# A change to a kernel

A Trainium2 kernel in Tile. Each change is traced through the code before it is run; then its result is given, and at the end why.

## The inputs

From the reference program:

~~~python
D_MODEL = 1024
BATCH = 1
SEQ = 128
DEPTH = 1
DEC_BATCH = 1
DEC_SEQ = 512
PAST_LEN = 128
F32 = jnp.float32
GRID_W = 64
DA_HEADS = 4
DA_HEAD_DIM = 64
DA_WIDTH = DA_HEADS * 2 * DA_HEAD_DIM
ROPE_PAIRS_PER_AXIS = DA_HEAD_DIM // 4
ROPE_BASE = 10000.0
Q_BLOCK = 128
RW_HEADS = 8
RW_HEAD_DIM = 64
RW_WIDTH = RW_HEADS * RW_HEAD_DIM
DECAY_LORA = 64
AAA_LORA = 64
GATE_LORA = 128
RW_COLS = 3 * RW_WIDTH + DECAY_LORA + AAA_LORA + GATE_LORA
RW_LNX_EPS = 64e-5
N_IN = 3 * DA_WIDTH + RW_COLS + 2 * D_MODEL
D_FF = 2816
CONV_W = 3
LN_EPS = 1e-5
ALPHA = (2.0 * DEPTH) ** 0.25
BETA = (8.0 * DEPTH) ** -0.25
kernel_name = 'hybrid_diffattn_birwkv7_prefix_dit_step'
_drawn_inputs = setup_inputs
def setup_inputs(seed: int = 0) -> dict:
    key = jax.random.key(seed)
    ks = iter(jax.random.split(key, 48))
    def nrm(shape, scale):
        return scale * jax.random.normal(next(ks), shape, F32)
    L = DEPTH
    D = D_MODEL
    return {
        'x_prompt': nrm((BATCH, SEQ, D), 1.0),
        'x_sample': nrm((DEC_BATCH, DEC_SEQ, D), 1.0),
        'cache_k': nrm((DEC_BATCH, L, PAST_LEN, DA_HEADS, 2, DA_HEAD_DIM), 1.0),
        'cache_v': nrm((DEC_BATCH, L, PAST_LEN, DA_HEADS, 2 * DA_HEAD_DIM), 1.0),
        'state_rwkv': nrm((DEC_BATCH, L, 2, RW_HEADS, RW_HEAD_DIM, RW_HEAD_DIM), 0.1),
        'c': nrm((DEC_BATCH, D), 1.0),
        'c_ctx': nrm((D,), 1.0),
        'w_ada': nrm((L, D, 6 * D), D ** -0.5),
        'b_ada': nrm((L, 6 * D), 0.02),
        'w_in': nrm((L, D, N_IN), D ** -0.5),
        'rw_mu': jax.random.uniform(next(ks), (L, 2, RW_COLS), F32, 0.0, 0.5),
        'rw_w0': nrm((L, 2, RW_WIDTH), 0.5),
        'rw_w_up': nrm((L, 2, DECAY_LORA, RW_WIDTH), 0.5 * DECAY_LORA ** -0.5),
        'rw_a0': nrm((L, 2, RW_WIDTH), 0.3),
        'rw_a_up': nrm((L, 2, AAA_LORA, RW_WIDTH), AAA_LORA ** -0.5),
        'rw_g_up': nrm((L, GATE_LORA, RW_WIDTH), GATE_LORA ** -0.5),
        'rw_k_k': 0.85 + nrm((L, RW_WIDTH), 0.05),
        'rw_k_a': 1.0 + nrm((L, RW_WIDTH), 0.05),
        'rw_r_k': nrm((L, RW_HEADS, RW_HEAD_DIM), 0.1),
        'rw_lnx_g': 1.0 + nrm((L, RW_WIDTH), 0.05),
        'rw_lnx_b': nrm((L, RW_WIDTH), 0.02),
        'da_lambda': nrm((L, 4, DA_HEAD_DIM), 0.1),
        'da_subln_g': 1.0 + nrm((L, 2 * DA_HEAD_DIM), 0.05),
        'w_o_attn': nrm((L, DA_WIDTH, D), DA_WIDTH ** -0.5),
        'w_o_rwkv': nrm((L, RW_WIDTH, D), RW_WIDTH ** -0.5),
        'w_out': nrm((L, D, D), BETA * D ** -0.5),
        'ln1_g': 1.0 + nrm((L, D), 0.05),
        'ln1_b': nrm((L, D), 0.02),
        'w_up': nrm((L, D, 2 * D_FF), D ** -0.5),
        'conv_w': nrm((L, CONV_W, D_FF), CONV_W ** -0.5),
        'conv_b': nrm((L, D_FF), 0.02),
        'w_down': nrm((L, D_FF, D), BETA * D_FF ** -0.5),
        'ln2_g': 1.0 + nrm((L, D), 0.05),
        'ln2_b': nrm((L, D), 0.02),
    }
def setup_inputs(seed=0):
    import zlib
    import numpy as np
    out = dict(_drawn_inputs(seed))
    spreads = {}
    factors = {'state_rwkv': 8.0,
     'rw_lnx_g': 8.0,
     'rw_lnx_b': 48.707,
     'da_lambda': 2.856,
     'da_subln_g': 8.0,
     'ln1_b': 2.996,
     'conv_b': 8.0,
     'ln2_b': 2.844}
    for name, (base, spread) in spreads.items():
        noise = np.random.default_rng([zlib.crc32(name.encode()), seed]).standard_normal(out[name].shape)
        drawn = base * np.exp(spread * noise) if base else spread * noise
        out[name] = __import__('jax').numpy.asarray(drawn.astype(out[name].dtype))
    for name, factor in factors.items():
        out[name] = (out[name] * factor).astype(out[name].dtype)
    return out
~~~

## The kernel

This version passes the check below. Parts that the changes do not touch are left out, as marked.

~~~python
import math
from contextlib import ExitStack
import numpy as np
import concourse.bass as bass
import concourse.tile as tile
from concourse import mybir
from concourse.masks import make_identity
from concourse._compat import with_exitstack
F32 = mybir.dt.float32
F32R = mybir.dt.float32r
AF = mybir.ActivationFunctionType
ALU = mybir.AluOpType
AX = mybir.AxisListType
PSUM = bass.MemoryType.PSUM
P = 128
TP, TS, T = 128, 512, 640
D = 1024
KB = D // P
DFF = 2816
# ... lines 20 to 25 left out
NCH = 10
CH = 64
# ... lines 28 to 41 left out
UPB = 1
# ... lines 43 to 60 left out
def tile_layer(ctx, tc, x_prompt, x_sample, cache_k, cache_v, state_rwkv, c, c_ctx, w_ada, b_ada, w_in,
# ... lines 62 to 66 left out
    def chain(prev, bi):
        if prev is not None:
            tc.add_manual_dep(bi.ins, prev.ins.name,
# ... lines 70 to 72 left out
    const = ctx.enter_context(tc.tile_pool(name="const", bufs=1))
    wpool = ctx.enter_context(tc.tile_pool(name="wpool", bufs=2))
    psD = ctx.enter_context(tc.tile_pool(name="psD", bufs=2, space=PSUM))
    ident = const.tile([P, P], F32, name="ident")
# ... lines 77 to 100 left out
        ps = pool.tile([P, 512], F32, name="ps_v", **kw)
# ... lines 102 to 109 left out
    def ada_steps(c0, n, load, ps, small):
        prev = [None]
        wd = n // 4
        bank = [ps]
        def step(kb):
            wa = load(w_ada[kb * P:(kb + 1) * P, c0:c0 + n])
            if bank[0] is None:
                bank[0] = psD.tile([P, 512], F32, name="ps_d")
            elif callable(bank[0]):
                bank[0] = bank[0]()
            ps = bank[0]
            for j in range(4):
                prev[0] = chain(prev[0], nc.tensor.matmul(ps[32 * j:32 * j + 32, 0:wd], s32[:, kb, :], wa[:, j * wd:(j + 1) * wd],
                                start=kb == 0, stop=kb == KB - 1))
# ... lines 124 to 149 left out
    def load_w(src, kb, ncol=P, lo_eng=None, pin=lambda i: i):
# ... lines 151 to 162 left out
    def pq(bi):
        if order[0]:
            order[1] = chain(order[1], bi)
        return bi
    def dense(*args):
        for _ in dense_steps(*args):
            pass
    def dense_steps(slabs, kb, xh, xl, evac, extra=0, new=None):
        pss = [None, None]
        for s0, n, wh, wl in slabs:
            for hf in range(2):
                sl = slice(hf * (HALF + extra), extra + (hf + 1) * HALF)
# ... lines 175 to 177 left out
                for k in range(n):
                    g = s0 + k
                    for z, (w, x) in enumerate(((wh, xh), (wh, xl), (wl, xh))):
                        pq(nc.tensor.matmul(pd, w[:, k, :], x[:, g, sl], start=g == 0 and z == 0, stop=g == kb - 1 and z == 2))
                        if k < n - 1 or z < 2 or s0 + n < kb:
                            yield 1
                if s0 + n == kb:
                    evac(hf, pd)
                    yield 1
    def split(hi, lo, src, lo_eng=None):
        nc.scalar.copy(out=hi, in_=src)
        (lo_eng or nc.vector).tensor_tensor(out=lo, in0=src, in1=hi.bitcast(F32), op=ALU.subtract)
# ... lines 190 to 199 left out
    hpool = h_ctx.enter_context(tc.tile_pool(name="hpool", bufs=1, side="right"))
    hh = hpool.tile([P, KB, 2 + T], F32R, name="hh")
    hl = hpool.tile([P, KB, 2 + T], F32R, name="hl")
    def project_in(w, evac, scale=1.0, new=None):
        def ev(hf, pd):
            if hf == 0:
                ev.bs = const.tile([P, 2], F32, name="bs", tag="bs", bufs=2)
                nc.vector.tensor_scalar(out=ev.bs, in0=pd[:, 0:2], scalar1=scale, scalar2=None, op0=ALU.mult)
                evac(slice(0, TP), pd[:, 2:2 + TP], ev.bs[:, 0:1])
                evac(slice(TP, HALF), pd[:, 2 + TP:2 + HALF], ev.bs[:, 1:2])
            else:
                evac(slice(HALF, T), pd, ev.bs[:, 1:2])
        yield from dense_steps(w, KB, hh, hl, ev, 2, new)
    W_RW = 1536
    psR = mixin.enter_context(tc.tile_pool(name="psR", bufs=1, space=PSUM))
    def bank(pool, tag, bufs=1):
        return pool.tile([P, 512], F32, name="ps_" + tag, tag=tag, bufs=bufs)
    cb = mixin.enter_context(tc.tile_pool(name="cb", bufs=1))
    mk = cb.tile([P, 2, P], F32, name="mk")
    nc.sync.dma_start(out=mk, in_=masks.rearrange("d p n -> p d n"))
    bl = cb.tile([P, 2, P], F32, name="bl")
    nc.sync.dma_start(out=bl, in_=blocks.rearrange("d p n -> p d n"))
    bones, cmat = bl[:, 0, :], bl[:, 1, :]
    scm = cb.tile([P, NCH, 65], mybir.dt.bfloat16, name="scm")
    nc.gpsimd.memset(scm, 1.0)
    nc.gpsimd.memset(scm[:, :, 0:1], 0.0)
    raw = [cb.tile([P, 644], F32, name=f"raw{i}") for i in range(2)]
    for rt in raw:
# ... lines 228 to 233 stand in the diff
        shb = sp.tile([P, 512], F32, name="shb")
        sh = sp.tile([P, KB, 32], F32, name="sh")
        shh, shl = (sp.tile([P, KB, 32], F32R, name=n_) for n_ in ("shh", "shl"))
        v0 = load_vecs(vecs0, 256, sp, nc.scalar)
        wfh, wfl = (sp.tile([P, KB, 4, P], F32R, name=n_) for n_ in ("wfh", "wfl"))
        wab = [sp.tile([P, KB, 256], F32, name=f"wa{q}") for q in range(6)]
        def load_first(b, blk):
            for s0 in (0, SLAB):
                ws = wst[2 * (b % 2) + s0 // SLAB]
                nc.sync.dma_start(out=ws, in_=w_in[s0 * P:(s0 + SLAB) * P, W_RW + blk * P:W_RW + (blk + 1) * P].rearrange("(k p) n -> p k n", p=P))
# ... lines 244 to 248 left out
        def ada1(ps, was, turned, dst, bias):
            n = len(was)
            prev = None
            for q, wa in enumerate(was):
                for k in range(4):
                    for j in range(4):
                        kb = 4 * (j // 2) + k
                        prev = chain(prev, pq(nc.tensor.matmul(ps[32 * j:32 * j + 32, q * P:(q + 1) * P], s32[:, kb, :],
                                     wa[:, kb, (j % 2) * P:(j % 2 + 1) * P], start=k == 0, stop=k == 3)))
            adas = sp.tile([P, n * P], F32, name="adas", tag=f"adas{n}", bufs=2 if n == 1 else 1)
            nc.scalar.copy(out=adas, in_=ps[:, 0:n * P])
            for q in range(n):
                pq(nc.tensor.transpose(out=turned[:, q * P:(q + 1) * P], in_=adas[:, q * P:(q + 1) * P], identity=ident))
            mt = turned.rearrange("p (q y j r) -> p y q j r", y=2, j=2, r=32)
            d4, b4 = dst.rearrange("p (q j) v -> p q j v", j=2), bias.rearrange("p (q j) -> p q j", j=2)
            for q in range(n):
                nc.vector.tensor_tensor(out=d4[:, q], in0=mt[:, 0, q, :, 0:2], in1=b4[:, q].unsqueeze(2).broadcast_to([P, 2, 2]), op=ALU.add)
                nc.vector.tensor_tensor(out=d4[:, q], in0=mt[:, 1, q, :, 0:2], in1=d4[:, q], op=ALU.add)
        def first_dense(b, pss, kbs):
            for hf in range(2):
                sl = slice(2 + hf * HALF, 2 + (hf + 1) * HALF)
                for kb in kbs:
                    for z, (w, x) in enumerate(((wfh, hh), (wfh, hl), (wfl, hh))):
                        pq(nc.tensor.matmul(pss[hf][:, 0:HALF], w[:, kb, b, :], x[:, kb, sl], start=kb == 0 and z == 0, stop=kb == KB - 1 and z == 2))
# ... lines 273 to 276 left out
        cv = vec("cc", 0, 16)
        nc.scalar.activation(out=sil, in_=cv, func=AF.Tanh, scale=0.5)
# ... lines 279 to 282 left out
        pss = [[psD.tile([P, 512], F32, name="ps_d") for _ in range(2)], [bank(psR, "m", 2) for _ in range(2)]]
        for q in range(4):
# ... lines 285 to 290 left out
            for k2 in range(2):
                kb = 2 * q + k2
                px, pe = bank(psR, "ch", 2), ps[:, (2 + k2) * P:(3 + k2) * P]
                for b in range(5):
                    pq(nc.tensor.transpose(out=px[:, b * P:(b + 1) * P] if b < 4 else pe, in_=xt[:, b, k2 * P:(k2 + 1) * P], identity=ident))
                for o, n, src, v in ((0, P, px[:, 0:P], 0), (P, 3 * P, px[:, P:4 * P], 1), (4 * P, P, pe, 1)):
                    hi, lo = (x[:, kb, 2 + o:2 + o + n] for x in (hh, hl))
# ... lines 298 to 309 left out
        ps, ps2 = (psS.tile([P, 512], F32, name="ps_ada", tag="ada") for _ in range(2))
# ... lines 311 to 315 left out
        ps = psS.tile([P, 512], F32, name="ps_ada", tag="ada")
# ... lines 317 to 321 left out
        nc.scalar.copy(out=shb[0:32, :], in_=ps[0:32, :])
        ps = psS.tile([P, 512], F32, name="ps_ada", tag="ada")
# ... lines 324 to 344 left out
    def token_shift(blk, out, pool, first=None, new=None):
# ... lines 346 to 352 left out
        elif first > 1:
            ps = firsts[first - 2]
            for v, cols, src in ((0, slice(0, TP), ps[0][:, 0:TP]), (1, slice(TP, HALF), ps[0][:, TP:HALF]), (1, slice(HALF, T), ps[1][:, 0:HALF])):
                evac(cols, src, bias0[:, first, v:v + 1])
        tmp = pool.tile([P, 650], F32, name="shtmp", tag="f", bufs=FB)[:, 0:642]
        nc.scalar.activation(out=tmp, in_=rt[:, 1:643], func=AF.Copy, scale=cmu[:, blk:blk + 1])
# ... lines 359 to 370 left out
    def pull(n):
        for _ in range(n):
            if next(flow[0], None) is None:
                while later:
                    later.pop(0)[1]()
                return False
            for x in later:
                x[0] -= 1
            while later and later[0][0] <= 0:
                later.pop(0)[1]()
        return True
    def side(n=1):
        while sides and n:
            n -= 1
            if next(sides[0], None) is None:
                del sides[0]
    def need(i, key):
        while key not in R[i] and pull(1):
            pass
    order[0] = True
    rwctx = ExitStack()
    FB = 8
    rp = rwctx.enter_context(tc.tile_pool(name="rp", bufs=1, reuse_waits="tile"))
    def ft(name, w=T):
        return rp.tile([P, 650], F32, name=name, tag="f", bufs=FB)[:, 0:w]
    lwf = ft("lwf")
    for _ in token_shift(12, lwf, rp, 0):
        pass
    nc.scalar.activation(out=lwf[0:64, :], in_=lwf[0:64, :], func=AF.Tanh)
    for x, o in ((xw, 0), (xa, 64)):
        here, there = slice(o, o + 64), slice(64 - o, 128 - o)
        nc.scalar.copy(out=x[here, :], in_=lwf[here, :])
        nc.vector.tensor_copy(out=x[there, :], in_=x[here, :])
        nc.vector.tensor_tensor(out=lw[here, :], in0=lwf[here, :], in1=x[here, :].bitcast(F32), op=ALU.subtract)
    for _ in token_shift(13, sg, rp, 1):
        pass
    nc.scalar.activation(out=sg, in_=sg, func=AF.Tanh, scale=0.5)
    nc.vector.tensor_scalar(out=sg, in0=sg, scalar1=0.5, scalar2=0.5, op0=ALU.mult, op1=ALU.add)
    R = [dict() for _ in range(4)]
    def rw_a(i):
        cs = slice(i * P, (i + 1) * P)
        upw = cb.tile([P, 2, P], F32, name="upw", tag="upw", bufs=1)
        nc.sync.dma_start(out=upw[0:64], in_=rw_w_up[:, :, cs].rearrange("d k n -> k d n"))
        nc.sync.dma_start(out=upw[64:128], in_=rw_a_up[:, :, cs].rearrange("d k n -> k d n"))
        ups_ = rp.tile([P, 2, 2, P], F32R, name="ups", tag="ups", bufs=UPB)
        for z, o in ((0, 0), (1, 64)):
# ... lines 417 to 430 stand in the diff
        yield from token_shift(8 + i, v, rp, None, newx())
        R[i].update(v_in=1)
    def rsqrt_heads(x, op, floor):
        ps = bank(psR, "m", 2)
        for b in range(5):
            pq(nc.tensor.matmul(ps[:, 2 * b:2 * b + 2], x[:, b * P:(b + 1) * P], bones[:, 0:P:64], start=True, stop=True))
        rn = rp.tile([P, 5, 2], F32, name="rn", tag="rn", bufs=2)
        nc.vector.tensor_scalar(out=rn, in0=ps[:, 0:10].rearrange("p (b e) -> p b e", e=2), scalar1=floor, scalar2=None, op0=op)
        for b0, b1 in RNB:
            nc.gpsimd.tensor_tensor(out=rn[:, b0:b1], in0=rn[:, b0:b1], in1=mhalf.unsqueeze(2).broadcast_to([P, b1 - b0, 2]), op=ALU.pow)
        return rn
    def spread(rn):
        rx = ft("rx").rearrange("p (b m) -> p b m", m=P)
        for b0, b1 in RNB:
            (nc.scalar.copy if RXA == 1 else nc.gpsimd.tensor_copy if RXA == 2 else nc.vector.tensor_copy)(
                out=rx[:, b0:b1].rearrange("p b (e m) -> p b e m", e=2), in_=rn[:, b0:b1].unsqueeze(3).broadcast_to([P, b1 - b0, 2, CH]))
        for hf in range(2):
            ps = bank(psR, "m", 2)
            for t0, n, b, o in ((0, 128, 0, 0), (128, 128, 1, 0), (256, 64, 2, 0), (0, 64, 2, 64), (64, 128, 3, 0), (192, 128, 4, 0))[3 * hf:3 * hf + 3]:
                pq(nc.tensor.matmul(ps[:, t0:t0 + n], rx[:, b, :], ident[:, o:o + n], start=True, stop=True))
            yield ps
    PE_ = [nc.vector if ch == "v" else nc.gpsimd for ch in PRE]
    def rw_b(i):
        r, kr, v, upw = (R[i][k] for k in ("r", "kr", "v", "upw"))
# ... lines 455 to 460 stand in the diff
        for hf, ps in enumerate(spread(rn)):
            sl = slice(hf * HALF, (hf + 1) * HALF)
            nc.vector.scalar_tensor_tensor(out=kk[:, sl], in0=kr[:, sl], scalar=vec("kk", i), in1=ps[:, 0:HALF], op0=ALU.mult, op1=ALU.mult)
            yield 1
        AR = [rp.tile([P, NCH, 2, CH], F32, name=f"AR{d}", tag=f"ar{d}", bufs=2) for d in range(2)]
        BK = [rp.tile([P, NCH, 2, CH], F32, name=f"BK{d}", tag="bk", bufs=2) for d in range(2)]
        gs = rp.tile([P, 2, 12], F32, name="gs", tag="gs", bufs=2)
        nc.gpsimd.memset(gs, 0.0)
        kfs = []
        r3, kk3 = (t.rearrange("p (c s) -> p c s", s=CH) for t in (r, kk))
        for d in range(2):
            ld = rp.tile([P, NCH, 65], F32, name="ld", tag="f", bufs=FB)
            ta = ft("ta")
            for hf in range(2):
                sl = slice(hf * HALF, (hf + 1) * HALF)
                ps = bank(psR, "m", 2)
                pq(nc.tensor.matmul(ps[:, 0:HALF], upw[:, 0, d, :], xw[:, sl], start=True, stop=False))
                pq(nc.tensor.matmul(ps[:, 0:HALF], upw[0:64, 0, d, :], lw[0:64, sl], start=False, stop=True))
                nc.scalar.activation(out=ld[:, 5 * hf:5 * hf + 5, 1:65], in_=ps[:, 0:HALF].rearrange("p (c s) -> p c s", s=CH), func=AF.Tanh, scale=0.5, bias=hw0[:, 4 * d + i:4 * d + i + 1])
                ps = bank(psR, "m", 2)
                pq(nc.tensor.matmul(ps[:, 0:HALF], upw[:, 1, d, :], xa[:, sl], start=True, stop=False))
                pq(nc.tensor.matmul(ps[:, 0:HALF], upw[64:128, 1, d, :], lw[64:128, sl], start=False, stop=True))
                nc.scalar.activation(out=ta[:, sl], in_=ps[:, 0:HALF], func=AF.Tanh, scale=0.5, bias=ha0[:, 4 * d + i:4 * d + i + 1])
                yield 1
# ... lines 485 to 487 left out
            yield 1
# ... lines 489 to 491 left out
            yield 1
            mid, tot = E[:, :, 32], E[:, :, 64]
            tm = rp.tile([P, NCH], F32, name="tm", tag="tm", bufs=2)
            nc.vector.tensor_tensor(out=tm, in0=tot, in1=mid, op=ALU.subtract)
            if d == 0:
                nc.vector.tensor_tensor(out=gs[:, 0, 0:9], in0=tm[:, 0:9], in1=E[:, 1:10, 32], op=ALU.add)
                nc.vector.tensor_copy(out=gs[:, 0, 1:2], in_=tm[:, 1:2])
                nc.vector.tensor_copy(out=gs[:, 0, 10:11], in_=E[:, 2, 32:33])
            else:
                nc.vector.tensor_tensor(out=gs[:, 1, 1:10], in0=E[:, 1:10, 32], in1=tm[:, 0:9], op=ALU.add)
                nc.vector.tensor_copy(out=gs[:, 1, 0:1], in_=E[:, 0, 32:33])
                nc.vector.tensor_copy(out=gs[:, 1, 10:11], in_=tm[:, 9:10])
            md = rp.tile([P, NCH], F32, name="md", tag="md", bufs=2)
            nc.vector.tensor_copy(out=md, in_=mid)
            Ec = E
            PE_[0].tensor_tensor(out=Ec, in0=E, in1=md.unsqueeze(2).broadcast_to([P, NCH, 65]), op=ALU.subtract)
            yield 1
            big = rp.tile([P, NCH, 65], F32, name="big", tag="f", bufs=FB)
            sgn = 1.0 if d == 0 else -1.0
            inc = slice(1, 65) if d == 0 else slice(0, 64)
            exc = slice(0, 64) if d == 0 else slice(1, 65)
            nc.scalar.activation(out=big, in_=Ec, func=AF.Exp, scale=sgn)
            inv = Ec[:, :, inc]
            nc.scalar.activation(out=inv, in_=inv, func=AF.Exp, scale=-sgn)
            yield 1
            rev = slice(None, None, 1 if d == 0 else -1)
            PE_[1].tensor_tensor(out=AR[d][:, :, 0, rev], in0=kk3, in1=big[:, :, exc], op=ALU.mult)
            PE_[2].tensor_tensor(out=AR[d][:, :, 1, :], in0=r3, in1=big[:, :, inc], op=ALU.mult)
            yield 1
            nb = BK[d][:, :, 0, rev]
            nc.vector.scalar_tensor_tensor(out=nb, in0=ta.rearrange("p (c s) -> p c s", s=CH), scalar=1.0, in1=kk3, op0=ALU.add, op1=ALU.mult)
            yield 1
            nc.vector.scalar_tensor_tensor(out=nb, in0=nb, scalar=-0.5, in1=inv, op0=ALU.mult, op1=ALU.mult)
            yield 1
            nc.vector.tensor_scalar(out=ta, in0=ta, scalar1=hka[:, i:i + 1], scalar2=hka1[:, i:i + 1], op0=ALU.mult, op1=ALU.add)
            kf = ta
            PE_[3].tensor_tensor(out=kf, in0=kr, in1=ta, op=ALU.mult)
            yield 1
            kfs.append(kf)
            nc.vector.tensor_tensor(out=BK[d][:, :, 1, rev], in0=kf.rearrange("p (c s) -> p c s", s=CH), in1=inv, op=ALU.mult)
            yield 1
        nc.scalar.activation(out=gs, in_=gs, func=AF.Exp)
        bon = kfs[0]
        PE_[4].tensor_tensor(out=bon, in0=kfs[0], in1=kfs[1], op=ALU.add)
        nc.vector.scalar_tensor_tensor(out=bon, in0=bon, scalar=vec("rk", i), in1=r, op0=ALU.mult, op1=ALU.mult)
        vrev = ft("vrev")
        nc.scalar.copy(out=vrev.rearrange("p (c s) -> p c s", s=CH), in_=v.rearrange("p (c s) -> p c s", s=CH)[:, :, ::-1])
# ... lines 539 to 545 stand in the diff
            prev = None
            for q in range(4):
                d, cc = (4 * j + q) // NCH, (4 * j + q) % NCH
# ... lines 549 to 555 stand in the diff
                if d0 == d1:
                    nc.vector.tensor_tensor(out=MS[:, q0:q0 + 4, :], in0=ps.rearrange("p (c s) -> p c s", s=P),
                                            in1=mk[:, d0:d0 + 1, :].broadcast_to([P, 4, P]), op=ALU.mult)
                else:
# ... lines 560 to 566 stand in the diff
        R[i].update(UV=UV)
        for d, src in ((0, v), (1, vrev)):
            for p0, n in ((0, 4), (4, 1)):
                ps = bank(psR, "m", 2)
                for q in range(n):
                    pq(nc.tensor.transpose(out=ps[:, q * P:(q + 1) * P], in_=src[:, (p0 + q) * P:(p0 + q + 1) * P], identity=ident))
                for par in range(2):
                    nc.scalar.copy(
                        out=UV[64:128, :, d, 2 * p0 + par:2 * (p0 + n):2, :].rearrange("p e c s -> p c e s"),
                        in_=ps[64 * par:64 * par + 64, 0:n * P].rearrange("p (c e s) -> p c e s", e=2, s=CH))
                yield 1
        BT = rp.tile([P, 2 * NCH, P], F32, name="BT", tag="bt")
        R[i].update(BT=BT)
        for g in range(5):
            ps = bank(psR, "m", 2)
            for q in range(4):
                dc = g * 4 + q
                pq(nc.tensor.transpose(out=ps[:, q * P:(q + 1) * P], in_=BK[dc // NCH][:, dc % NCH, :, :], identity=ident))
            nc.scalar.copy(out=BT[:, g * 4:g * 4 + 4, :], in_=ps.rearrange("p (c s) -> p c s", s=P))
            yield 1
        UVf = UV.rearrange("p e d c s -> p e (d c) s")
        for g in range(3):
            n = 8 if g < 2 else 4
            ps = bank(psR, "m", 2)
            for q in range(n):
                for e in range(2):
                    pq(nc.tensor.matmul(ps[64 * e:64 * e + 64, q * 64:q * 64 + 64], MS[64:128, e * 20 + g * 8 + q, 0:64],
                                        UVf[64:128, e, g * 8 + q, :], start=True, stop=True))
            for e in range(2):
                nc.scalar.copy(out=UVf[0:64, e, g * 8:g * 8 + n, :], in_=ps[64 * e:64 * e + 64, 0:n * 64].rearrange("p (k s) -> p k s", s=CH))
            yield 1
        R[i].update(d_in=1)
    def rw_i(i):
        MS = R[i]["MS"]
        X = rp.tile([104, 32, 32], F32, name="X", tag="st")
        tmp = rp.tile([104, 256], F32, name="tmpx", tag="tmpx")
        nc.gpsimd.memset(X[32:64], 0.0)
        prev = None
        for y in range(2):
            ps = bank(psR, "m", 2).rearrange("p (t s) -> p t s", s=32)
            for t in range(16):
# ... lines 608 to 616 stand in the diff
            n = 31 - j
            tv = tmp[:, 0:j * n].rearrange("p (t r) -> p t r", r=j)
            nc.vector.tensor_tensor(out=tv, in0=X[:, j:j + 1, 0:j].broadcast_to([104, n, j]),
# ... lines 620 to 626 stand in the diff
        for y in (1, 0):
            ps = bank(psR, "m", 2)
            for u in (3, 2, 1, 0):
                c0 = 128 * (4 * y + u)
                prev = chain(prev, pq(nc.tensor.transpose(out=ps[:, 104 * u:104 * u + 104], in_=Xf[:, c0:c0 + 128], identity=ident[0:104, 0:104])))
            for q in range(4):
                for b in range(2):
                    t0 = 32 * b + 16 * y + q
# ... lines 635 to 646 stand in the diff
            g, sl = ix % 4, ix // 4
            pq(nc.tensor.matmul(ps[32 * g:32 * g + 32, sl * 32:sl * 32 + 32], MS[0:32, ix, 32:64], Y11[:, ix, :], start=True, stop=True))
# ... lines 649 to 655 stand in the diff
            pq(nc.tensor.matmul(ps[32 * g:32 * g + 32, sl * 32:sl * 32 + 32], Vt[32:64, ix, :], MS[32:64, ix, 32:64], start=True, stop=True))
        for g in range(4):
# ... lines 658 to 718 stand in the diff
            pq(nc.tensor.transpose(out=ps[0:64, d * P:(d + 1) * P], in_=FS[:, d, :], identity=ident))
        nc.scalar.copy(out=fo, in_=ps[0:64, 0:256].rearrange("p (d k) -> p d k", d=2))
        for d in range(2):
            nc.sync.dma_start(out=new_s[d, 2 * i:2 * i + 2].rearrange("e v k -> v e k"), in_=fo[:, d, :].rearrange("p (e k) -> p e k", e=2))
# ... lines 723 to 728 stand in the diff
            vals = [(d, cc, 0) for cc in range(c0, c0 + n) for d in range(2)]
            states = [(d, cc, 1) for cc in range(c0, c0 + n) for d in range(2) if (d, cc) not in ((0, 0), (1, 1))]
            todo = vals + states
            prev = None
            for z, (d, cc, kind) in enumerate(todo):
                for e in range(2):
                    hs = slice(64 * e, 64 * e + 64)
# ... lines 736 to 742 stand in the diff
        for hf in range(2):
            sl = slice(hf * HALF, (hf + 1) * HALF)
            ps = bank(psR, "m", 2)
# ... lines 746 to 751 stand in the diff
            yield 1
        for hf, ps in enumerate(spread(rn)):
            sl = slice(hf * HALF, (hf + 1) * HALF)
            nc.vector.tensor_tensor(out=yc[:, sl], in0=yc[:, sl], in1=ps[:, 0:HALF], op=ALU.mult)
            yield 1
        for hf in range(2):
            sl = slice(hf * HALF, (hf + 1) * HALF)
            ps = bank(psR, "m", 2)
            pq(nc.tensor.matmul(ps[:, 0:HALF], bones, bon[:, sl], start=True, stop=True))
            nc.vector.tensor_tensor(out=v[:, sl], in0=ps[:, 0:HALF], in1=v[:, sl], op=ALU.mult)
            yield 1
        nc.vector.scalar_tensor_tensor(out=yc, in0=yc, scalar=vec("lxg", i), in1=v, op0=ALU.mult, op1=ALU.add)
        for hf in range(2):
            sl = slice(hf * HALF, (hf + 1) * HALF)
            ps = bank(psR, "m", 2)
            pq(nc.tensor.matmul(ps[:, 0:HALF], gup, sg[:, sl], start=True, stop=True))
            nc.vector.scalar_tensor_tensor(out=yc[:, sl], in0=yc[:, sl], scalar=vec("lxb", i), in1=ps[:, 0:HALF], op0=ALU.add, op1=ALU.mult)
            yield 1
        nc.sync.dma_start(out=yr_dram[i], in_=yc)
    fctx = ExitStack()
    OB = 4
    AQ = nc.scalar
    PQ = nc.sync
    fl = fctx.enter_context(tc.tile_pool(name="fill", bufs=1, side="right", reuse_waits="tile"))
    rope = fl.tile([P, 2, 72], F32, name="rope")
    nc.sync.dma_start(out=rope, in_=rope_t.rearrange("a p n -> p a n"))
    def turn(eng, x, a):
        x3 = x.rearrange("p (y x) -> p y x", x=64)
        eng.tensor_tensor(out=x3, in0=x3, in1=rope[:, a, 0:8].unsqueeze(2).broadcast_to([P, 8, 64]), op=ALU.mult)
        eng.tensor_tensor(out=x3, in0=x3, in1=rope[:, a, 8:72].unsqueeze(1).broadcast_to([P, 8, 64]), op=ALU.mult)
    def values(n4):
# ... lines 783 to 786 left out
        def turned():
            vs = fl.tile([P, 5, P], F32, name="vs", tag="o", bufs=OB)
            for z0, nz in ((0, 4), (4, 1)):
                ps = new()
                for z in range(nz):
                    pq(nc.tensor.transpose(out=ps[:, z * P:(z + 1) * P], in_=vt[:, (z0 + z) * P:(z0 + z + 1) * P], identity=ident))
                nc.vector.tensor_copy(out=vs[:, z0:z0 + nz, :], in_=ps[:, 0:nz * P].rearrange("p (b n) -> p b n", n=P))
            AQ.dma_start(out=v_dram[n4].rearrange("b p n -> p b n"), in_=vs)
            AQ.dma_start(out=new_v[:, n4 * P:(n4 + 1) * P], in_=vs[:, 0, :])
        yield from project_in(load_w(w_in[:, 1024 + n4 * P:1024 + (n4 + 1) * P], KB), evac, new=new)
        behind(14, turned)
    def qk(h, col, out, scale, new):
        w = load_w(w_in[:, col:col + P], KB)
        def evac(cols, pd, bias):
            nc.scalar.activation(out=out[:, cols], in_=pd, func=AF.Identity, scale=scale, bias=bias)
        yield from project_in(w, evac, scale, new)
# ... lines 803 to 808 left out
    def qk_head(h):
        def ot(name, dt=F32):
            return fl.tile([P, T], dt, name=name, tag="o", bufs=OB)
        for z, (col, scale) in enumerate(((h * P, 0.125), (512 + h * P, 1.0))):
            t_ = ot("qkt")
            new = newx()
            dst = qk_dram[z, h]
# ... lines 816 to 818 left out
            yield from qk(h, col, t_, scale, new)
            if z == 1:
                def turned(ck=ck, t_=t_, dst=dst, new=new):
                    ps = new()
                    pq(nc.tensor.transpose(out=ps[:, 0:P], in_=ck[:, 0:P], identity=ident))
                    pq(nc.tensor.transpose(out=ps[:, P:2 * P], in_=t_[:, 0:P], identity=ident))
                    nc.vector.tensor_copy(out=ck[:, P:3 * P], in_=ps[:, 0:2 * P])
                    AQ.dma_start(out=new_k[:, h * P:(h + 1) * P], in_=ck[:, 2 * P:3 * P])
                    co = ck.bitcast(F32R)
                    split(co[:, 3 * P:4 * P], co[:, 4 * P:5 * P], ck[:, P:2 * P], nc.gpsimd)
                    for y in range(2):
                        nc.sync.dma_start(out=dst[y, :, T:T + P], in_=ck[:, (3 + y) * P:(4 + y) * P])
                    stored(t_, dst)
                behind(14, turned)
            else:
                stored(t_, dst)
    def stored(t_, dst):
        hi = fl.tile([P, T], F32R, name="qkh", tag="o", bufs=OB)
        split(hi, t_.bitcast(F32R), t_, nc.gpsimd)
        AQ.dma_start(out=dst[0, :, 0:T], in_=hi.bitcast(F32))
        PQ.dma_start(out=dst[1, :, 0:T], in_=t_)
    g_dram = tc.dram_tile([2, KB, P, T], F32, name="g_dram")
    qk_dram = tc.dram_tile([2, 4, 2, P, T + P], F32, name="qk_dram")
    def gate(br, n):
        tg = fl.tile([P, T], F32, name="tg", tag="o", bufs=OB)
        col = 3328 + br * D + n * P
        def ev_g(cols, pd, bias):
            nc.scalar.activation(out=tg[:, cols], in_=pd, func=AF.Tanh, scale=0.5, bias=bias)
        yield from project_in(load_w(w_in[:, col:col + P], KB), ev_g, 0.5, newx())
        AQ.dma_start(out=g_dram[br, n], in_=tg)
    xctx = ExitStack()
    vals, heads_, gates = ([lambda z=z: values(z) for z in range(4)], [lambda z=z: qk_head(z) for z in range(4)],
                           [lambda z=z: gate(1 - z // 8, z % 8) for z in range(16)])
    pairs_ = [lambda i=i: rw_a(i) for i in range(4)]
# ... lines 853 to 858 stand in the diff
        if i:
            rw_e(i - 1)
        rw_c(i)
        need(i, "v_in")
        sides.append(rw_d(i))
        if i:
            sides.append(rw_f(i - 1))
        rw_i(i)
        if i < 3:
            need(i + 1, "rk_in")
            sides.append(rw_b(i + 1))
        rw_m(i)
        while sides:
            side()
            pull(3)
    rw_e(3)
    pull(12)
    for _ in rw_f(3):
        pull(8)
    while pull(1):
# ... lines 879 to 902 left out
    ps = abank("T")
# ... lines 904 to 906 left out
    def load_head(h):
        qs, kh, kl = [], [], []
        for m in range(2):
            rows = slice(64 * m, 64 * m + 64)
# ... lines 911 to 951 left out
        ps = T2[:, P:2 * P]
# ... lines 953 to 1009 left out
    opool = op_ctx.enter_context(tc.tile_pool(name="opool", bufs=1, side="right", reuse_waits="tile"))
    oph, opl = (opool.tile([P, 7, 4, HALF], F32R, name=f"op{x}") for x in "hl")
    mpool_ctx = ExitStack()
    mpool = mpool_ctx.enter_context(tc.tile_pool(name="mpool", bufs=1, side="right", reuse_waits="tile"))
    mh = mpool.tile([P, KB, T], F32R, name="mh")
    ml = mpool.tile([P, KB, T], F32R, name="ml")
    with tc.tile_pool(name="yp", bufs=2, reuse_waits="tile") as yp:
# ... lines 1017 to 1051 left out
    def load_up(j, pool):
# ... lines 1053 to 1058 left out
        for q in range(4):
            k0, c0 = 4 * (q % 2), DFF * (q // 2)
# ... lines 1061 to 1063 left out
    with tc.tile_pool(name="p_out", bufs=1, reuse_waits="tile") as po:
# ... lines 1065 to 1099 left out
        po2 = ada_ctx.enter_context(tc.tile_pool(name="p_out2", bufs=1, reuse_waits="tile"))
        zs = slice(512, 1024)
        wo = []
        for k in range(KB):
            ws = wpool.tile([P, 512], F32, name="ws", tag="ws", bufs=3)
            pin(nc.sync.dma_start(out=ws, in_=w_out[k * P:(k + 1) * P, zs]))
            hi, lo = ((po if k < 4 else po2).tile([P, 512], F32R, name=f"{n_}{k}") for n_ in ("woh", "wol"))
# ... lines 1107 to 1109 left out
        for t5 in range(5):
# ... lines 1111 to 1119 left out
            for k0 in (0, 4):
# ... lines 1121 to 1123 left out
                for k in range(4):
                    if k in (EVA if t5 < 4 else EVZ):
                        nc.scalar.activation(out=hf[:, k0 + k, :], in_=pt[:, k * P:(k + 1) * P], func=AF.Identity,
                                             scale=sc2[:, 0, k0 + k, v:v + 1], bias=sc2[:, 1, k0 + k, v:v + 1])
# ... lines 1128 to 1141 left out
    with tc.tile_pool(name="mlp", bufs=2, reuse_waits="tile") as mp:
# ... lines 1143 to 1173 left out
        def ffn_block(j):
# ... lines 1175 to 1192 left out
            def put(h, other, ps):
                for dst, sl in halves(h):
                    x0, x1 = (other[:, sl], ps[:, sl]) if sl.start == 0 else (five(other[:, sl]), five(ps[:, sl]))
                    nc.vector.tensor_tensor(out=dst, in0=x0, in1=x1, op=ALU.add)
# ... lines 1197 to 1201 left out
            pq = product(5, 5)
# ... lines 1203 to 1251 left out
        gs = {}
# ... lines 1253 to 1260 left out
        for j0, n in zip(starts, groups):
# ... lines 1262 to 1285 left out
            ep = op_ctx.enter_context(tc.tile_pool(name="ep", bufs=1, side="right", reuse_waits="tile"))
# ... lines 1287 to 1346 left out
    for i, (shape, _) in enumerate(_OUTS):
# ... lines 1348 to 1352 left out
~~~

## The check

Each version is built for the chip and then run in the instruction-level simulator with its race detector on. The run must end, and the outputs must be finite and agree with the reference within bounds. A version can fail by a data race, a semaphore race, a deadlock, NaN or inf, wrong values, a read of memory that it has not written, or a refusal by the build. The simulator fills memory that was never written with NaN and refuses most reads of bytes that still belong to an earlier tile. Tile gives a tile its slot at its first write; tiles of one tag take their slots in the order in which the code first writes them, while other ready work may be reordered; a deadlock over slots is found when the kernel is built.

## Change 1, to the kernel above

~~~diff
--- before.py
+++ after.py
@@ -228,6 +228,8 @@
         nc.gpsimd.memset(rt, 0.0)
     lw, xw, xa = (cb.tile([P, T], F32R, name=n_) for n_ in ("lw", "xw", "xa"))
     sg = cb.tile([P, T], F32, name="sg")
+    eye2 = cb.tile([P, CH], F32, name="eye2")
+    nc.gpsimd.tensor_tensor(out=eye2, in0=ident[:, 0:64], in1=ident[:, 64:128], op=ALU.add)
     with tc.tile_pool(name="start", bufs=1) as sp, tc.tile_pool(name="psS", bufs=2, space=PSUM) as psS:
         xts = [sp.tile([P, 5, 256], F32, name=f"xt{q}") for q in range(4)]
         wst = [sp.tile([P, SLAB, P], F32, name=f"wst{q}") for q in range(4)]
@@ -417,14 +419,9 @@
             here, there = slice(o, o + 64), slice(64 - o, 128 - o)
             nc.scalar.copy(out=ups_[here, z], in_=upw[here])
             nc.gpsimd.tensor_tensor(out=ups_[there, z], in0=upw[here], in1=ups_[here, z].bitcast(F32), op=ALU.subtract)
-        gup = cb.tile([P, P], F32, name="gup", tag="gup", bufs=2)
-        nc.sync.dma_start(out=gup, in_=rw_g_up[:, cs])
-        st_in = cb.tile([64, 2, 2, 64], F32, name="st_in", tag="st_in", bufs=2)
-        for d in range(2):
-            nc.sync.dma_start(out=st_in[:, d], in_=state_rwkv[d, 2 * i:2 * i + 2].rearrange("h v k -> v h k"))
         r, kr = (rp.tile([P, T], F32, name=n_, tag="rk", bufs=2) for n_ in ("r", "kr"))
         v = rp.tile([P, T], F32, name="v", tag="v", bufs=2)
-        R[i].update(r=r, kr=kr, v=v, upw=ups_, gup=gup, st_in=st_in)
+        R[i].update(r=r, kr=kr, v=v, upw=ups_)
         yield from token_shift(4 + i, kr, rp, 2 if i == 0 else None, None if i == 0 else newx())
         yield from token_shift(i, r, rp, 3 if i == 0 else None, None if i == 0 else newx())
         R[i].update(rk_in=1)
@@ -455,6 +452,7 @@
         kk = ft("kk")
         nc.scalar.activation(out=kk, in_=kr, func=AF.Square, scale=vec("kk", i))
         yield 1
+        yield 1
         rn = rsqrt_heads(kk, ALU.max, 1e-24)
         for _ in range(4):
             yield 1
@@ -539,7 +537,10 @@
         R[i].update(AR=AR, BK=BK, gs=gs, bon=bon, vrev=vrev)
         yield 1
     def rw_c(i):
-        AR, BK, v, vrev = (R[i][k] for k in ("AR", "BK", "v", "vrev"))
+        AR, BK = (R[i][k] for k in ("AR", "BK"))
+        st_in = cb.tile([64, 2, 2, 64], F32, name="st_in", tag="st_in", bufs=1)
+        for d in range(2):
+            nc.sync.dma_start(out=st_in[:, d], in_=state_rwkv[d, 2 * i:2 * i + 2].rearrange("h v k -> v h k"))
         MS = rp.tile([P, 4 * NCH, P], F32, name="MS", tag="ms")
         for j in range(5):
             pss = [bank(psR, "m", 2), bank(psR, "ch", 2)]
@@ -549,7 +550,7 @@
                 for e in range(2):
                     hs = slice(64 * e, 64 * e + 64)
                     prev = chain(prev, pq(nc.tensor.matmul(pss[e][:, q * P:(q + 1) * P], BK[d][hs, cc, :, :], AR[d][hs, cc, :, :], start=True, stop=True)))
-            pull(4)
+            pull(5)
             d0, d1 = 4 * j // NCH, (4 * j + 3) // NCH
             for e, ps in enumerate(pss):
                 q0 = e * 20 + 4 * j
@@ -560,7 +561,7 @@
                     nc.vector.tensor_tensor(out=MS[:, q0:q0 + 4, :].rearrange("p (d c) s -> p d c s", d=2),
                                             in0=ps.rearrange("p (d c s) -> p d c s", d=2, s=P),
                                             in1=mk.unsqueeze(2).broadcast_to([P, 2, 2, P]), op=ALU.mult)
-        R[i].update(MS=MS)
+        R[i].update(MS=MS, st_in=st_in)
     def rw_d(i):
         BK, v, vrev, MS = (R[i][k] for k in ("BK", "v", "vrev", "MS"))
         UV = rp.tile([P, 2, 2, NCH, CH], F32, name="UV", tag="uv")
@@ -608,9 +609,10 @@
                 for b in range(2):
                     rows = slice(32 * b, 32 * b + 32)
                     prev = chain(prev, pq(nc.tensor.matmul(ps[64 * b:64 * b + 40, t, :], MS[rows, :, 32 * b + 16 * y + t], ident[rows, rows], start=True, stop=True)))
+                if t % 8 == 7:
+                    pull(6)
             for b in range(2):
                 (nc.scalar.copy if b else nc.vector.tensor_copy)(out=X[64 * b:64 * b + 40, 16 * y:16 * y + 16, :], in_=ps[64 * b:64 * b + 40])
-        pull(8)
         Xf = X.rearrange("p t s -> p (t s)")
         nc.vector.memset(Xf[:, ::33], 1.0)
         for j in range(1, 31):
@@ -620,7 +622,7 @@
                                     in1=X[:, j + 1:32, j:j + 1].broadcast_to([104, n, j]), op=ALU.mult)
             nc.vector.tensor_tensor(out=X[:, j + 1:32, 0:j], in0=X[:, j + 1:32, 0:j], in1=tv, op=ALU.add)
             side()
-            pull(5)
+            pull(4)
         while "d_in" not in R[i]:
             side()
             pull(4)
@@ -635,12 +637,12 @@
                     (nc.scalar.copy if b else nc.vector.tensor_copy)(
                         out=MS[32 * b:32 * b + 32, :, t0:t0 + 13:4],
                         in_=ps[32 * q:32 * q + 32, 0:416].rearrange("p (u r) -> p r u", u=4)[:, 64 * b:64 * b + 40, :])
-        pull(10)
+        pull(16)
     def rw_m(i):
         AR, BT, UV, gs, st_in, MS = (R[i][k] for k in ("AR", "BT", "UV", "gs", "st_in", "MS"))
         Y11 = rp.tile([32, 40, 32], F32, name="Y11", tag="bk", bufs=2)
         nc.vector.transpose(out=Y11, in_=MS[0:32, :, 0:32])
-        pull(10)
+        pull(14)
         Vt = rp.tile([64, 40, 32], F32, name="Vt", tag="bk", bufs=2)
         ps = bank(psR, "m", 2)
         for ix in range(40):
@@ -649,7 +651,7 @@
         for g in range(4):
             (nc.scalar.copy if g % 2 else nc.vector.tensor_copy)(
                 out=Vt[32:64, g::4, :], in_=ps[32 * g:32 * g + 32, 0:320].rearrange("p (c s) -> p c s", s=32))
-        pull(8)
+        pull(12)
         ps = bank(psR, "m", 2)
         for ix in range(40):
             g, sl = ix % 4, ix // 4
@@ -658,61 +660,94 @@
             (nc.scalar.copy if g % 2 else nc.vector.tensor_copy)(
                 out=MS[0:32, g::4, 32:64], in_=ps[32 * g:32 * g + 32, 0:320].rearrange("p (c s) -> p c s", s=32))
         ST = rp.tile([P, 2, NCH, CH], F32, name="ST", tag="st")
+        FS = rp.tile([P, 2, CH], F32, name="FS", tag="fs")
         ps = bank(psR, "m", 2)
         for d in range(2):
             pq(nc.tensor.transpose(out=ps[:, d * 64:d * 64 + 64], in_=st_in[:, d, :, :], identity=ident[0:64, 0:64]))
             nc.vector.tensor_scalar(out=ST[:, d, 2 if d == 0 else 9, :], in0=ps[:, d * 64:d * 64 + 64],
                                     scalar1=gs[:, d, 10:11], scalar2=None, op0=ALU.mult)
-        pull(6)
-        FS = rp.tile([P, 2, CH], F32, name="FS", tag="fs")
-        UVf = UV.rearrange("p e d c s -> p e (d c) s")
-        def gap():
-            side()
-            pull(7)
-        def step(ins, rs, state, last):
+        groups_ = [[(0, c) for c in range(2, 6)], [(1, c) for c in range(6, 10)], [(0, c) for c in range(6, 10)],
+                   [(1, c) for c in range(2, 6)], [(0, 0), (0, 1), (1, 0), (1, 1)]]
+        at, qq = {}, {}
+        def turned(g):
+            ps = bank(psR, "m", 2)
+            for q, (d, cc) in enumerate(groups_[g]):
+                pq(nc.tensor.transpose(out=ps[0:64, q * P:(q + 1) * P], in_=AR[d][:, cc, 0, :], identity=ident))
+            def put():
+                at[g] = rp.tile([64, 4, P], F32, name="AT", tag="at")
+                nc.scalar.copy(out=at[g], in_=ps[0:64].rearrange("p (q f) -> p q f", f=P))
+            return put
+        def solved(g):
             ps = bank(psR, "ch", 2)
-            r1, pu, pst = (ps[:, 128 * q:128 * q + 128] for q in range(3))
-            if state:
-                for k, (d, cc) in enumerate(ins):
+            for q, (d, cc) in enumerate(groups_[g]):
+                for z in range(2):
                     for e in range(2):
-                        pq(nc.tensor.matmul(r1[64 * e:64 * e + 64, k * 64:k * 64 + 64], AR[d][64 * e:64 * e + 64, cc, 0, :],
-                                         ST[64 * e:64 * e + 64, d, cc, :], start=True, stop=True))
-                R1 = rp.tile([64, 2, 2, CH], F32, name="R1", tag="r1", bufs=2)
+                        rhs = UV[0:64, e, d, cc, :] if z else at[g][:, q, 64 * e:64 * e + 64]
+                        pq(nc.tensor.matmul(ps[64 * e:64 * e + 64, 256 * z + 64 * q:256 * z + 64 * q + 64], MS[0:64, e * 20 + d * NCH + cc, 0:64],
+                                            rhs, start=True, stop=True))
+            qq[g] = rp.tile([64, 2, 4, CH], F32, name="QQ", tag="qq")
+            ds = groups_[g][0][0], groups_[g][-1][0]
+            c0 = groups_[g][0][1]
+            for e in range(2):
+                src = ps[64 * e:64 * e + 64]
+                (nc.scalar.copy if e else nc.vector.tensor_copy)(out=qq[g][:, e], in_=src[:, 0:256].rearrange("p (q f) -> p q f", f=CH))
+                if ds[0] == ds[1]:
+                    dst, sv = UV[0:64, e, ds[0], c0:c0 + 4, :], src[:, 256:512].rearrange("p (q f) -> p q f", f=CH)
+                else:
+                    dst, sv = UV[0:64, e, :, 0:2, :], src[:, 256:512].rearrange("p (d q f) -> p d q f", d=2, f=CH)
+                (nc.vector.tensor_copy if e else nc.scalar.copy)(out=dst, in_=sv)
+        def joined(g):
+            ps, pc = bank(psR, "m", 2), bank(psR, "ch", 2)
+            for q, (d, cc) in enumerate(groups_[g]):
+                for z in range(2):
+                    for e in range(2):
+                        rhs = MS[0:64, e * 20 + d * NCH + cc, 64:128] if z else BT[0:64, d * NCH + cc, 64 * e:64 * e + 64]
+                        pq(nc.tensor.matmul(ps[64 * e:64 * e + 64, 256 * z + 64 * q:256 * z + 64 * q + 64], qq[g][:, e, q, :], rhs, start=True, stop=True))
+            for q, (d, cc) in enumerate(groups_[g]):
                 for e in range(2):
-                    nc.vector.tensor_tensor(out=R1[:, e], in0=UVf[0:64, e, rs, :], op=ALU.add,
-                                            in1=r1[64 * e:64 * e + 64, :].rearrange("p (k s) -> p k s", s=CH))
-                gap()
-            for k, (d, cc) in enumerate(ins):
+                    pq(nc.tensor.matmul(pc[64 * e:64 * e + 64, 64 * q:64 * q + 64], BT[:, d * NCH + cc, 64 * e:64 * e + 64], UV[:, e, d, cc, :],
+                                        start=True, stop=True))
+            c0 = groups_[g][0][1]
+            for d, q0, n in ((groups_[g][0][0], 0, 4),) if g < 4 else ((0, 0, 2), (1, 2, 2)):
+                for z in range(2):
+                    nc.vector.tensor_tensor(out=AR[d][:, c0:c0 + n, z, :], in0=ps[:, 256 * z + 64 * q0:256 * z + 64 * (q0 + n)].rearrange("p (q f) -> p q f", f=CH), op=ALU.add,
+                                            in1=AR[d][:, c0:c0 + n, 1, :] if z else eye2.unsqueeze(1).broadcast_to([P, n, CH]))
+            if g == 4:
+                for q, dst in ((0, ST[:, 0, 1, :]), (1, FS[:, 0, :]), (2, FS[:, 1, :]), (3, ST[:, 1, 0, :])):
+                    d, cc = groups_[g][q]
+                    nc.scalar.activation(out=dst, in_=pc[:, 64 * q:64 * q + 64], func=AF.Copy, scale=gs[:, d, cc:cc + 1])
+            else:
+                d = groups_[g][0][0]
+                lo, hi = (2, 9) if d == 0 else (3, 10)
+                a, b = max(c0, lo), min(c0 + 4, hi)
+                nc.vector.tensor_tensor(out=ST[:, d, a + 1 - 2 * d:b + 1 - 2 * d, :], in0=pc[:, 64 * (a - c0):64 * (b - c0)].rearrange("p (q f) -> p q f", f=CH),
+                                        in1=gs[:, d, a:b].unsqueeze(2).broadcast_to([P, b - a, CH]), op=ALU.mult)
+        def step(ins):
+            ps = bank(psR, "ch", 2)
+            for k, (d, cc, dst) in enumerate(ins):
                 for e in range(2):
-                    ix = e * 20 + d * NCH + cc
-                    pq(nc.tensor.matmul(pu[64 * e:64 * e + 64, k * 64:k * 64 + 64], MS[0:64, ix, 0:64],
-                                     R1[:, e, k, :] if state else UV[0:64, e, d, cc, :], start=True, stop=True))
-            for e in range(2):
-                (nc.scalar.copy if e else nc.vector.tensor_copy)(
-                    out=UVf[0:64, e, rs, :], in_=pu[64 * e:64 * e + 64, :].rearrange("p (k s) -> p k s", s=CH))
-            gap()
-            if last is None:
-                return
-            for k, (d, cc) in enumerate(ins):
-                for e in range(2):
-                    pq(nc.tensor.matmul(pst[64 * e:64 * e + 64, k * 64:k * 64 + 64], BT[:, d * NCH + cc, 64 * e:64 * e + 64],
-                                     UV[:, e, d, cc, :], start=True, stop=True))
-            for k, (d, cc) in enumerate(ins):
-                dst = FS[:, d, :] if last else ST[:, d, cc + 1 - 2 * d, :]
-                src = pst[:, k * 64:k * 64 + 64]
-                g = gs[:, d, cc:cc + 1]
-                if not state:
-                    nc.vector.tensor_scalar(out=dst, in0=src, scalar1=g, scalar2=None, op0=ALU.mult)
-                else:
-                    S0g = rp.tile([P, CH], F32, name="S0g", tag="s0g", bufs=3)
-                    nc.scalar.activation(out=S0g, in_=ST[:, d, cc, :], func=AF.Copy, scale=g)
-                    nc.vector.scalar_tensor_tensor(out=dst, in0=src, scalar=g, in1=S0g, op0=ALU.mult, op1=ALU.add)
-            gap()
-        need(i, "v_in")
-        for s in range(8):
-            step([(0, 2 + s), (1, 9 - s)], slice(2 + s, 20 - s, 17 - 2 * s), True, None if s == 7 else False)
-            if s < 2:
-                step([(0, s), (1, 1 - s)], slice(s, 12 - s, 11 - 2 * s), s == 1, s == 1)
+                    hs = slice(64 * e, 64 * e + 64)
+                    pq(nc.tensor.matmul(ps[hs, k * 64:k * 64 + 64], AR[d][hs, cc, 0, :], ST[hs, d, cc, :], start=True, stop=True))
+            for k, (d, cc, dst) in enumerate(ins):
+                nc.vector.scalar_tensor_tensor(out=dst, in0=ps[:, k * 64:k * 64 + 64], scalar=gs[:, d, cc:cc + 1], in1=dst, op0=ALU.mult, op1=ALU.add)
+        for v in range(10):
+            put = turned(v + 1) if 0 < v < 4 else None
+            if v == 0:
+                turned(0)()
+                pull(10)
+                put = turned(1)
+            if 1 <= v <= 5:
+                joined(v - 1)
+            if v < 5:
+                solved(v)
+            if put:
+                put()
+            if v > 2:
+                s = v - 3
+                step([(d, cc, ST[:, d, cc + 1 - 2 * d, :]) for d, cc in ((0, 2 + s), (1, 9 - s))] +
+                     ([(0, 1, FS[:, 0, :]), (1, 0, FS[:, 1, :])] if v == 7 else []))
+            side(3)
+            pull(14)
         ps = bank(psR, "m", 2)
         fo = rp.tile([64, 2, P], F32, name="fo", tag="tmpx")
         for d in range(2):
@@ -723,6 +758,8 @@
         R[i].update(UV=UV, ST=ST)
     def rw_e(i):
         AR, MS, UV, ST = (R[i][k] for k in ("AR", "MS", "UV", "ST"))
+        gup = cb.tile([P, P], F32, name="gup", tag="gup", bufs=1)
+        nc.sync.dma_start(out=gup, in_=rw_g_up[:, i * P:(i + 1) * P])
         y = ft("y")
         for c0, n in ((0, 2), (2, 8)):
             ps = bank(psR, "m", 2)
@@ -736,7 +773,7 @@
                     w, x = (ST[hs, d, cc, :], AR[d][hs, cc, 1, :]) if kind else (UV[:, e, d, cc, :], MS[:, e * 20 + d * NCH + cc, 64:128])
                     prev = chain(prev, pq(nc.tensor.matmul(ps[hs, (cc - c0) * 64:(cc - c0) * 64 + 64], w, x, start=z == 0, stop=z == len(todo) - 1)))
             nc.scalar.copy(out=y[:, c0 * 64:(c0 + n) * 64], in_=ps[:, 0:n * 64])
-        R[i].update(y=y)
+        R[i].update(y=y, gup=gup)
     def rw_f(i):
         v, bon, gup, y = (R[i][k] for k in ("v", "bon", "gup", "y"))
         yc, sd = ft("yc"), ft("sd")
@@ -746,6 +783,8 @@
             pq(nc.tensor.matmul(ps[:, 0:HALF], cmat, y[:, sl], start=True, stop=True))
             nc.vector.tensor_copy(out=yc[:, sl], in_=ps[:, 0:HALF])
             nc.scalar.activation(out=sd[:, sl], in_=ps[:, 0:HALF], func=AF.Square, scale=0.125)
+            yield 1
+        for _ in range(2):
             yield 1
         rn = rsqrt_heads(sd, ALU.add, LNX_EPS)
         for _ in range(4):
@@ -853,6 +892,7 @@
     works = [pairs_[0]] + vals[0:3] + [pairs_[1], vals[3]] + heads_[0:2] + [pairs_[2]] + heads_[2:4] + gates[0:1] + [pairs_[3]] + gates[1:]
     flow[0] = (x for f in works for x in f())
     need(0, "rk_in")
+    pull(44)
     for _ in rw_b(0):
         pull(3)
     for i in range(4):
~~~

### Trace

1. Hunks in order.
 - cb gains `eye2` [128,64], written by gpsimd from `ident`.
 - rw_a loses `gup` and `st_in`.
 - rw_b gains one `yield 1`.
 - rw_c gains the `st_in` load (bufs=1), drops its reads of `v` and `vrev`, and pulls 5 instead of 4.
 - rw_i gets `pull(6)` at t=7 and 15, `pull(4)` in the j loop and `pull(16)` at the end.
 - rw_m gets larger pulls. The serial recurrence becomes `turned`, `solved`, `joined`, `step` with tags "at" and "qq" (one buffer each); "r1" and "s0g" go. AR is rewritten in place.
 - rw_e loads `gup` (bufs=1); rw_f yields more often; `pull(44)` comes before rw_b(0).

2. Space, in bytes per partition. Added: `eye2` 256, "at" 4·128·4 = 2048, "qq" 2·4·64·4 = 2048, total 4352. Removed: "r1" 2·1024 = 2048, "s0g" 3·256 = 768, one `gup` 512, one `st_in` 1024, total 4352. The net is 0: cb shrinks by 1280 and rp grows by 1280.

3. `eye2`: row p of `ident[:, 0:64]` plus `ident[:, 64:128]` has a one at p mod 64. Both inputs and the output are in SBUF, legal for GpSimd. `ident` comes from const before this point; its fill is among the lines left out, but it is the identity used by every transpose. This is the per-head identity that `joined` wants.

4. Is the algebra the same? The old code had R1 = U + AᵀS, with A = `AR[d][hs,cc,0,:]` as lhsT; U' = MᵀR1, with M = `MS[0:64, ix, 0:64]`; S' = g(S + Bᵀ[U';V]).
 - `turned` transposes AR to [time, 128 channels], so columns 64e.. hold head e.
 - `solved` gives QQ = Mᵀ·AT, [time, channel], and Mᵀ·UV as the state-free U.
 - `joined` z=0 gives QQᵀ·B [channel in, channel out] plus `eye2`. As lhsT in `step` it yields (I + BᵀQQ)S, which is the old state term.
 - z=1 adds QQᵀ·`MS[0:64, .., 64:128]` to AR's second plane. rw_e multiplies that plane by ST, and UV by MS, so the state part of U reaches y through AR instead of UV.
 - `step` writes g·ps + dst, with dst already g·pc.
 The forms agree, and the scales `gs[:, d, cc]` are the same ones.

5. Indices of ST. Group 0 (d=0, c 2..5): a=2, b=6, writing ST 3..6. Group 2 (c 6..9): a=6, b=9, writing 7..9. Group 1 (d=1, c 6..9): b=10, writing 5..8. Group 3 (c 2..5): a=3, writing 2..4 from pc columns 64..255. Seeds are ST[0,2] and ST[1,9]. Group 4 writes ST[0,1], FS0, FS1 and ST[1,0]. rw_e skips only (0,0) and (1,1), so every state it reads has a writer. FS is first written whole by these two activations, before `step` accumulates on it.

6. Order over v.
 - v=0: turned(0), put, turned(1), solved(0), put(1).
 - v=1: turned(2), joined(0), solved(1), put(2).
 - v=3: turned(4), joined(2), solved(3), put(4), then step s=0 on (0,2),(1,9), whose groups 0 and 1 were joined at v=1 and 2.
 - v=5: joined(4).
 - v=7: s=4 uses (0,6),(1,5), joined at v=3 and 4, plus (0,1),(1,0), joined at v=5 with ST[0,1] and ST[1,0] ready.
 - v=9: s=6, (0,8) into ST 9 and (1,3) into ST 2; both exist.
 Does `joined` overwrite an AR plane still wanted? turned(g) reads it two v earlier, and its other reader before that is rw_c. `step` and rw_e want the new values.

7. Single slots: can "at" or "qq" lock? put(v+1) follows solved(v), the last reader of at[v]. solved(v) writes qq[v] after joined(v-1) has read qq[v-1]. Each wait points backwards in the code. FS and `fo` follow earlier uses likewise.

8. PSUM. At v=1..3 one "m" bank holds the transposes of turned(v+1), joined takes the other "m" and a "ch", and solved takes a "ch". No pull or side lies between turned and put. Each writer precedes its evacuation, and a third request waits only on earlier evacuations. Widths: joined 512 columns, step at most 256. Each matmul is its own start-and-stop group in its own columns, so the clearing of written bits, which the Trainium skill's PSUM page says covers a bank and quadrant without touching data, harms nothing. ACT and DVE reading halves of one bank are ordered by Tile's same-bank tracking.

9. Operands: each DVE op here has one PSUM input (`in0`); in1 is SBUF. The z=1 add overlaps its input exactly. Outputs of `qq` at partitions 0:64 from 64:128 are ordinary copies. `UV[0:64, e, :, 0:2, :]` is [64,2,2,64], matching `sv` viewed with d=2; group 4 lists d first, so the order matches.

10. `st_in` with one buffer: rw_c(i) loads it after rw_m(i-1) has transposed it, and rw_m takes it from R[i], set at the end of rw_c. `gup`: rw_e(i-1) loads it; rw_f(i-1) is the only reader and is drained by `while sides` before rw_e(i). rw_f's generator reads R after rw_e has run. Nothing reads the removed rw_a entries.

11. Do larger pulls run rw_a too far ahead? That would be the deadlock: `pq` fixes PE order, and "rk", "ups" and "v" have few slots. One project_in is about 48 units (24 matmuls by two halves). After pair 0's rk, pair 1 begins near 48+144 = 192, pair 2 near 576, pair 3 near 960.
 - `pull(44)` and rw_b(0), about 31 yields by 3, reach about 137, before 192: `ups` and "rk" of pair 0 are free before pair 1 starts.
 - Iteration 0: rw_c 25, rw_i 24+120+16, rw_m 14+12+10+140 = 176, giving about 500; rw_b(1) is drained before 576.
 - Iteration 1: rw_c and rw_i reach about 690, rw_m about 865. Pair 2's v is finished near 720 and needs v(0), held until rw_f(0) ends. rw_d takes about 13 sides and rw_f about 15; the j loop gives 30, so rw_f(0) ends first.
 - Iteration 1 ends with rw_b(2) drained near 875, before 960; in iteration 2 v(3), near 1104, comes after rw_f(1).
 Yields in the omitted part of token_shift only lengthen the flow, and `need` catches a shortfall.

12. The removed `need(i, "v_in")` in rw_m: the main loop still runs it before `sides.append(rw_d(i))`. The "f" tag: sides run one generator at a time, so rw_f is over before rw_b(i+1); kk, two ta, the ld/E pair, big, the kept bon and a shtmp still make about eight, a set that existed with the old gaps. The exact tag of E is left out, so no more is claimed. Tag "bk": Y11 and Vt are first written before any side call in rw_m, ahead of BK(i+1).

13. The pulls inside the rw_i transposes hold one "m" bank, less than rw_c holds (one "m", one "ch") across its own pull. `prev` is chained in emission order, agreeing with `pq`.

14. Nothing fails. The riskiest access is the in-place rewrite of AR in `joined`; it closes on `put = turned(v + 1)` preceding that group's join by two rounds. Residual risk is numerical (an explicit transition in fp32) and slot timing in omitted lines. The forecast is a pass.

Verdict before the run: it passes the check (chance of passing: 86 in 100).

### Result

The version passed the check. It also gave the right result on a Trainium2 chip.

## Why change 1 passed

A near version read memory that it had not written, or went out of bounds:

~~~text
RuntimeError: Attempt to read data for sbuf tensor AT_2058 (id: 179) accessed memory that's potentially conflicting with
  - AT_1920 (line 676, id: 166)
~~~

From that version to this one:

~~~diff
--- before.py
+++ after.py
@@ -674,6 +674,8 @@
             for q, (d, cc) in enumerate(groups_[g]):
                 pq(nc.tensor.transpose(out=ps[0:64, q * P:(q + 1) * P], in_=AR[d][:, cc, 0, :], identity=ident))
-            at[g] = rp.tile([64, 4, P], F32, name="AT", tag="at")
-            return lambda: nc.scalar.copy(out=at[g], in_=ps[0:64].rearrange("p (q f) -> p q f", f=P))
+            def put():
+                at[g] = rp.tile([64, 4, P], F32, name="AT", tag="at")
+                nc.scalar.copy(out=at[g], in_=ps[0:64].rearrange("p (q f) -> p q f", f=P))
+            return put
         def solved(g):
             ps = bank(psR, "ch", 2)
@@ -730,7 +732,7 @@
                 nc.vector.scalar_tensor_tensor(out=dst, in0=ps[:, k * 64:k * 64 + 64], scalar=gs[:, d, cc:cc + 1], in1=dst, op0=ALU.mult, op1=ALU.add)
         for v in range(10):
-            put = turned(0 if v == 0 else v) if v < 5 and v != 1 else None
+            put = turned(v + 1) if 0 < v < 4 else None
             if v == 0:
-                put()
+                turned(0)()
                 pull(10)
                 put = turned(1)
~~~

The easiest break is the single-slot "at" tile. `solved(g)` reads `at[g]`, so `put` for group g must come earlier in the code; here the next `put` also comes after that read. `put = turned(v + 1) if 0 < v < 4 else None` ensures both. Round 0 writes `at[0]` through `turned(0)()`, runs `solved(0)`, then writes `at[1]`. Rounds 1 to 3 run `solved(v)` and then write `at[v + 1]`. Groups 0 to 4 are all filled before use.

In the near version, round 0 behaves the same and round 1 uses `at[1]`. At v=2, `turned(2)` makes the AT tile and `solved(2)` reads it before `put()` has written it. The only bytes in the slot are an earlier AT's. The message says this: a read of `AT_2058` meets memory of `AT_1920`, likely `at[2]` and `at[1]`; it does not name the groups.

The deciding rule, a read after its own tile's first write, comes from the stated check and the message. Moving the `tile()` call into `put` is not what fixes the order, because a slot comes at the first write. That move alone, with the old index, was not run.

`joined(g)` rewrites AR only after `turned(g)` has read it, in code order. The chip run also gave the right result.

The trace in hindsight. The forecast was right. Steps 6 and 7 decided it: the round order and "put(v+1) follows solved(v)".

Step 6 is false for one group: "turned(g) reads it two v earlier". For group 0, `turned(0)` runs at v=0 and `joined(0)` at v=1, one round; groups 1 to 4 have two. Step 14's "by two rounds" is true of groups 2 to 4, which `put = turned(v + 1)` turns, but it leaves out group 0. The order holds either way.

The space sums, ST indices and pull totals recount correctly. Steps 11 and 12 rested partly on left-out lines of `token_shift` and `rw_b`; step 12's "f" count was a guess. The pass settles the build-time slot doubt and the numerical doubt for this test.

To carry over. When a producer is split into a start and a deferred copy across software-pipelined rounds, list for the first rounds which group each copy writes and which group the consumer reads, and check that each copy precedes its own consumer and follows the previous reader of a single slot.
